# A change to a kernel

A Trainium2 kernel in raw Bass. Each change is traced through the code before it is run; then its result is given, and at the end why.

## The inputs

From the reference program:

~~~python
D_MODEL = 2048
BATCH = 1
SEQ = 256
DEPTH = 1
DEC_BATCH = 8
DEC_SEQ = 4
PAST_LEN = 2048
PAGE_SIZE = 128
N_HEADS = 16
N_KV_HEADS = 4
HEAD_DIM = 64
Q_GROUP = N_HEADS // N_KV_HEADS
ATTN_WIDTH = N_HEADS * HEAD_DIM
KV_WIDTH = N_KV_HEADS * HEAD_DIM
WINDOW = 128
ATTN_BLOCK = 128
ROPE_THETA = 10000.0
POOL_WINDOWS = (2, 4, 8, 16)
N_POOL_GROUPS = 4
POOL_WIDTH = D_MODEL // 2
POOL_GROUP = POOL_WIDTH // N_POOL_GROUPS
POOL_OUT_GROUP = D_MODEL // N_POOL_GROUPS
POOL_HIST = max(POOL_WINDOWS) - 1
IN_WIDTH = ATTN_WIDTH + 2 * KV_WIDTH + POOL_WIDTH + 2 * D_MODEL
PEER_HEADS = 8
N_KEYS = 128
N_EXPERTS = N_KEYS * N_KEYS
D_KEY = 256
HALF_KEY = D_KEY // 2
PEER_TOPK = 16
PEER_CHUNK = 128
ALPHA = (2.0 * DEPTH) ** 0.25
BETA = (8.0 * DEPTH) ** -0.25
LN_EPS = 1e-5
NEG_INF = -1e30
kernel_name = 'hybrid_pool_swa_peer_decode_step'
_drawn_inputs = setup_inputs
def setup_inputs(seed: int = 0) -> dict:
    key = jax.random.key(seed)
    ks = jax.random.split(key, 24)
    f32 = jnp.float32
    buf = min(WINDOW, PAST_LEN)
    nrm = lambda k, shape, scale: jax.random.normal(k, shape, f32) * scale
    return {
        'x_prompt': nrm(ks[0], (BATCH, SEQ, D_MODEL), 1.0),
        'x_sample': nrm(ks[1], (DEC_BATCH, DEC_SEQ, D_MODEL), 1.0),
        'cache_k': nrm(ks[2], (DEC_BATCH, buf, N_KV_HEADS, HEAD_DIM), 1.0),
        'cache_v': nrm(ks[3], (DEC_BATCH, buf, N_KV_HEADS, HEAD_DIM), 1.0),
        'state_pool': nrm(ks[4], (DEC_BATCH, POOL_HIST, POOL_WIDTH), 1.0),
        'w_in': nrm(ks[5], (D_MODEL, IN_WIDTH), D_MODEL ** -0.5),
        'b_in': nrm(ks[6], (IN_WIDTH,), 0.02),
        'attn_sinks': nrm(ks[7], (N_HEADS,), 0.5),
        'w_attn_br': nrm(ks[8], (ATTN_WIDTH, D_MODEL), ATTN_WIDTH ** -0.5),
        'w_pool': nrm(ks[9], (N_POOL_GROUPS, POOL_GROUP, POOL_OUT_GROUP), POOL_GROUP ** -0.5),
        'pool_scale': 1.0 + nrm(ks[10], (N_POOL_GROUPS, POOL_OUT_GROUP), 0.1),
        'w_out': nrm(ks[11], (D_MODEL, D_MODEL), BETA * D_MODEL ** -0.5),
        'ln1_g': 1.0 + nrm(ks[12], (D_MODEL,), 0.02),
        'ln1_b': nrm(ks[13], (D_MODEL,), 0.02),
        'w_query': nrm(ks[14], (D_MODEL, PEER_HEADS * D_KEY), D_MODEL ** -0.5),
        'sub_keys': nrm(ks[15], (PEER_HEADS, 2, N_KEYS, HALF_KEY), HALF_KEY ** -0.5),
        'peer_u': nrm(ks[16], (N_EXPERTS, D_MODEL), D_MODEL ** -0.5),
        'peer_v': nrm(ks[17], (N_EXPERTS, D_MODEL), BETA),
        'ln2_g': 1.0 + nrm(ks[18], (D_MODEL,), 0.02),
        'ln2_b': nrm(ks[19], (D_MODEL,), 0.02),
    }
def setup_inputs(seed=0):
    import zlib
    import numpy as np
    out = dict(_drawn_inputs(seed))
    spreads = {}
    factors = {'b_in': 2.763, 'attn_sinks': 8.0, 'ln2_g': 2.841, 'ln2_b': 2.912}
    for name, (base, spread) in spreads.items():
        noise = np.random.default_rng([zlib.crc32(name.encode()), seed]).standard_normal(out[name].shape)
        drawn = base * np.exp(spread * noise) if base else spread * noise
        out[name] = __import__('jax').numpy.asarray(drawn.astype(out[name].dtype))
    for name, factor in factors.items():
        out[name] = (out[name] * factor).astype(out[name].dtype)
    return out
~~~

## The kernel

This version passes the check below. Parts that the changes do not touch are left out, as marked.

~~~python
from contextlib import ExitStack
import numpy as np
import concourse.bass as bass
from concourse import mybir
F32 = mybir.dt.float32
F32R = mybir.dt.float32r
U32 = mybir.dt.uint32
ALU = mybir.AluOpType
ACT = mybir.ActivationFunctionType
AX_X = mybir.AxisListType.X
P = 128
D = 2048
# ... lines 13 to 15 left out
T = SEQ + NS
# ... lines 17 to 24 left out
PH, NK, HK, TOPK = 8, 128, 128, 16
# ... lines 26 to 29 left out
KT = D // P
HU = KT * P // 2
CH = 3
TC = T // CH
NHALF = 2 * PH
PHASES = {"u": (8, 1), "kv": (4, 1), "q": (8, 1), "gates": (32, 1), "pool": (2, 8), "attn": (8, 2),
          "out": (16, 1), "query": (16, 1), "peer_u": (128, 1), "peer_v": (128, 2)}
UNIT0, OUT0 = {}, {}
_u = _o = 0
for _name, (_n, _k) in PHASES.items():
    UNIT0[_name], OUT0[_name] = _u, _o
    _u += _n
    _o += _n * _k
UNITS = _u
BLOCKS = 16
ACT_EV0 = {"u": 0, "kv": 8, "q": 12, "gates": 20, "query": 52, "peer_u": 68}
DVE_EV0 = {"pool": 0, "attn": 16, "out": 32, "peer_v": 48}
NORM_EV0 = DVE_EV0["out"], DVE_EV0["peer_v"] + 16 * (BLOCKS - 1)
SAMPLE_UNITS = 8
HEAD_UNITS = (32 - SAMPLE_UNITS) // QG
# ... lines 50 to 59 left out
FIRST_UNITS = 4
PIECES = 8
W8 = KT * P // PIECES
ROT = (0, 1, 3, 4)
KEY_BANK = (2, 5)
TW = T + 8
# ... lines 66 to 102 left out
class Tally:
    def __init__(self, sem):
        self.sem, self.base, self.k = sem, 0, 0
    def inc(self, instruction):
        instruction.then_inc(self.sem, 1)
# ... lines 108 to 112 left out
    def stop(self, n):
        assert self.k == self.per, (self.k, self.per)
        self.base, self.k = 0, self.saved + n * self.per
def layer(nc, xT, w_in, w_pool, w_attn, w_out, w_query, keysT, peer_u, peer_v, vecs, consts,
# ... lines 117 to 119 left out
    with ctx:
        def sb(name, shape, dt=F32):
            return ctx.enter_context(nc.sbuf_tensor(name, shape, dt))
        def sem(name):
            return ctx.enter_context(nc.semaphore(name))
# ... lines 125 to 136 left out
        gb = sb("query_of_g_b", [P, 2, 2])
        with (nc.sbuf_tensor("g_stage", [P, 2, P, TG], F32) as gs,
              nc.sbuf_tensor("gate_T", [P, T], F32) as gT,
              nc.sbuf_tensor("gate_hi", [P, T], F32R) as gh,
              nc.sbuf_tensor("gate_lo", [P, T], F32R) as gl):
            pass
        bh = sb("b_hi", [P, KT, TW], F32R)
        bl = sb("b_lo", [P, KT, TW], F32R)
        head = 2 * 4 * T + 2 * 2 * 8 * T
# ... lines 146 to 151 stand in the diff
            assert off + n <= F.shape[1], (off, shape, F.shape)
            ap = F[:, off:off + n]
            names = "abcd"[:len(shape)]
            if len(shape) > 1:
                ap = ap.rearrange(f"p ({' '.join(names)}) -> p {' '.join(names)}",
                                  **dict(zip(names, shape)))
            return ap, off + n
        GG, o_front = carve(0, 32, T)
        RAW2, _ = carve(0, 2, KT * P)
        WH2, WL2 = (t.rearrange("p k t -> p (k t)")[:, 0:2 * KT * P].rearrange("p (u n) -> p u n", u=2)
                    for t in (bh, bl))
# ... lines 163 to 165 left out
        for _ in range(2):
# ... lines 167 to 180 left out
        RT[1], _ = carve(o_front + 8 * (16 + SEQ) + 8 * DB * 20, 4, T)
# ... lines 182 to 186 left out
        VS, o2 = carve(o2, KW)
        SX, o2 = carve(o2, 4, 8)
        QW, o2 = carve(o2, 2, QG, NS)
        PS, o = carve(o_front, 2, 4, P)
        QS, o = carve(o, 2, T)
        SP_, o = carve(o, 4, 2 * WIN)
# ... lines 193 to 202 stand in the diff
        CI, o = carve(o, CH, PH, TOPK)
        X1, o = carve(o, CH, PH, TOPK)
        X2, o = carve(o, CH, PH, TOPK)
        GA, o = carve(o, CH, PH, TOPK)
        I1, o = carve(o, CH, PH, TOPK)
        I2, o = carve(o, CH, PH, TOPK)
        CS1, o = carve(o, CH, PH, 1)
# ... lines 210 to 215 stand in the diff
        I1T, o_ab = carve(max(o, o_ab + 6 * TOKS * P), T)
        I2T, o_ab = carve(o_ab, T)
        GS, o_ab = carve(o_ab, TOKS, P)
        ps = ctx.enter_context(nc.psum_tensor("ps", [P, 8, 512], F32))
        SB4 = ps[:, 2:6, :]
        TB = ps[:, 6, :]
        OB = ps[:, 7, :]
        SUM, SUMSQ = ps[:, 2, 0:T], ps[:, 5, 0:T]
        LNP = (OB[:, 0:T], ps[:, 2, 0:T])
        TMP, RSTD = ps[:, 5, 0:T], TB[:, 0:T]
        STAT = ps[0:TOK3, 3, 0:3], ps[0:TOK3, 4, 0:3]
        S3 = GG[0:TOK3, 29, 128:146].rearrange("p (n c) -> p n c", c=3)
        RP, RP1 = ps[0:TOK3, 4, 3:6], ps[0:TOK3, 4, 6:9]
# ... lines 229 to 233 left out
        def V(name):
            return vec[:, VEC[name][0]:VEC[name][1]]
        loaded = [sem(f"half_loaded_{n}") for n in range(4)]
        hi_ready, lo_ready = sem("hi_ready"), sem("lo_ready")
        outs_done = sem("outs_done")
        ev_act, ev_dve = sem("evicted_by_act"), sem("evicted_by_dve")
        x_loaded = [sem(f"x_loaded_{n}") for n in range(8)]
        w_loaded = [[sem(f"first_w_loaded_{q}_{u}") for u in range(FIRST_UNITS)] for q in range(PIECES)]
        w0_hi, w0_lo = sem("first_w_hi"), sem("first_w_lo")
        vec_in = sem("vec_in")
        x_hi, x_lo = sem("x_hi_ready"), sem("x_lo_ready")
        consts_in, caches_in, state_in, keys_in, x_again = (
            sem(n) for n in ("consts_in", "caches_in", "state_in", "keys_in", "x_again"))
        d_split, k_rope, q_rope = sem("pooled_split"), sem("k_rotated"), sem("q_rotated")
        q_side = sem("sample_q_side_by_side")
        dve = sem("dve_order")
        v_turned, v_copied = sem("v_turned"), sem("v_copied")
        sc_cache, sc_copied, sc_turned = sem("s_cache_scores"), sem("s_scores_copied"), sem("s_scores_turned")
        s_sm, s_exp, s_prob = sem("s_shifted"), sem("s_exp"), sem("s_probs")
        s_pt, s_ptc, s_pv, s_oh, s_ol = (sem(n) for n in (
            "s_probs_turned", "s_probs_copied", "s_pv", "s_o_hi", "s_o_lo"))
        h_q, h_scores, h_sm, h_exp, h_prob = (sem(n) for n in (
            "h_q_staged", "h_scores", "h_shifted", "h_exp", "h_probs"))
        h_pt, h_ptc, h_pv, h_oh, h_ol = (sem(n) for n in (
            "h_probs_turned", "h_probs_copied", "h_pv", "h_o_hi", "h_o_lo"))
        ln_pe, ln_dve, n_aff, n_hi, n_lo = (sem(n) for n in (
            "ln_pe", "ln_dve", "ln_scaled", "h_hi", "h_lo"))
        n_full, y_affine = sem("h_ready"), sem("y_affine_by_dve")
        ln_mean, ln_pcentred = sem("ln_mean"), sem("ln_centred_by_pool")
        ln_centred, ln_var, ln_sqrt, y_normed = (sem(n) for n in (
# ... lines 264 to 270 stand in the diff
        oh_ready, g_ev, g_stored = sem("onehots_ready"), sem("gates_evicted"), sem("gates_stored")
        a_stored = [sem("gelu_stored_0"), sem("gelu_stored_1")]
        blk_in = [sem("block_in_0"), sem("block_in_1")]
        act_ready, y_init = sem("gated_ready"), sem("y_init")
        stored, u_stored, kv_stored = sem("outputs_stored"), sem("u_stored"), sem("kv_stored")
        ones_set = sem("ones_set")
        u_rows, state_set = sem("u_rows_gathered"), sem("pool_state_set")
# ... lines 278 to 280 left out
        def bc(ap, axis, n):
            a = ap.unsqueeze(axis)
# ... lines 283 to 285 left out
        def block_piece(sp, b, s, n, i=None):
            if n < 2:
                dst, src = AB[:, s, 4 * n:4 * n + 4, :].rearrange("p e t -> p (e t)"), \
                    a_dram[bass.ds(2 * b + n, 1)].rearrange("a p n -> p (a n)")
            else:
                w = slice(0, 5) if n == 2 else slice(5, WITH)
                dst, src = GB[:, s, w, :], g_dram[bass.ds(b, 1), :, w, :].rearrange("a p w n -> p (a w) n")
# ... lines 293 to 297 left out
        def gate_bank(j, t):
            return ps[:, 2 + 2 * (j % 2) + t // 2, 256 * (t % 2):256 * (t % 2) + 256].rearrange(
# ... lines 300 to 304 left out
        def o_tiles(t, m, c):
            return t[:, 8:16, c * P:c * P + P].rearrange("p (a b) t -> p a b t", a=2)[
                :, :, bass.ds(m, 1), :].rearrange("p a b t -> p a (b t)")
# ... lines 308 to 312 left out
        def norm_first(ve, own, link, n, take, scale):
            marks, done = {}, NORM_EV0[n]
            def centre(e):
                ve.wait_ge(ev_dve, done + e + 1)
                ve.scalar_tensor_tensor(out=R[:, e, :], in0=TB[:, 0:T], scalar=-float(KT // 2), in1=R[:, e, :],
                                        op0=ALU.mult, op1=ALU.add).then_inc(shifted, 1)
            def centre_ahead(e):
                marks[e] = own.inc(ve.scalar_tensor_tensor(
                    out=R[:, e, :], in0=TB[:, 0:T], scalar=-float(KT // 2) / scale, in1=R[:, e, :],
                    op0=ALU.mult, op1=ALU.add))
            def add_sum(e):
# ... lines 324 to 330 left out
                else:
                    ve.tensor_tensor(SUMF, SUM, R[:, e, :], ALU.add).then_inc(ln_dve, 1)
            def add_square(e):
# ... lines 334 to 338 left out
                if e < KT - 2:
                    ve.tensor_tensor(SUMSQ, SUMSQ, SQ[:, e % 2], ALU.add).then_inc(sq_added, 1)
                else:
                    ve.tensor_tensor(SQF, SUMSQ, SQ[:, e % 2], ALU.add).then_inc(ln_dve, 1)
# ... lines 343 to 345 left out
                    ve.scalar_tensor_tensor(out=bl[:, e, 0:T], in0=R[:, e, :], scalar=V("g1")[:, e:e + 1],
                                            in1=bh[:, e, 0:T].bitcast(F32), op0=ALU.mult, op1=ALU.subtract)\
# ... lines 348 to 354 left out
            ve.tensor_tensor(FIRST, R[:, 0, :], R[:, 1, :], ALU.add).then_inc(ln_dve, 1)
# ... lines 356 to 371 left out
        def norm_tile(act, n, e):
# ... lines 373 to 376 left out
            if n == 0:
                act.activation(bh[:, e, 0:T], R[:, e, :], ACT.Copy, scale=V("g1")[:, e:e + 1]).then_inc(gr_hi, 1)
        def norm_stats(ve, link):
            ve.wait_ge(ln_pe, 2)
            ve.tensor_copy(MEAN, LNP[0]).then_inc(ln_mean, 1)
# ... lines 382 to 392 left out
        def norm_last(ve, link):
            by_pool = [2 * p + j for p in POOL_PAIRS for j in range(2)]
            own_tiles = [e for e in range(KT) if e not in by_pool]
            def affine(e):
                ve.wait_ge(n_aff, KT + e + 1)
                ve.tensor_scalar(R[:, e, :], R[:, e, :], V("g2")[:, e:e + 1], V("b2")[:, e:e + 1],
                                 ALU.mult, ALU.add).then_inc(y_affine, 1)
            def centre(e):
                ve.tensor_tensor(R[:, e, :], R[:, e, :], LNP[0], ALU.subtract).then_inc(ln_centred, 1)
# ... lines 402 to 415 left out
            ve.tensor_tensor(DIAG, bc(ident[0:TOK3, 0:TOK3], 1, 3), bc(RP1, 2, TOK3), ALU.mult).then_inc(ln_dve, 1)
# ... lines 417 to 419 left out
            for e in range(KT):
# ... lines 421 to 424 left out
                ve.tensor_tensor(R[:, e, :], R[:, e, :], RSTD, ALU.mult).then_inc(n_aff, 1)
# ... lines 426 to 429 left out
        def norm_pool(pool):
            pool.wait_ge(ln_mean, 2)
            for p in POOL_PAIRS:
                r = R[:, 2 * p:2 * p + 2, :]
                pool.tensor_tensor(r, r, bc(MEAN, 1, 2), ALU.subtract).then_inc(ln_pcentred, 1)
# ... lines 435 to 449 left out
        def last_sums(pe):
# ... lines 451 to 467 left out
            pe.matmul(RSTD, ONE, DIAG.rearrange("p c t -> p (c t)"), start=True, stop=True).then_inc(ln_pe, 1)
        def values(pe, c, probs):
            for g in range(KVH):
                r = slice(64 * (g % 2), 64 * (g % 2) + 64)
# ... lines 472 to 477 left out
        def _(sp):
# ... lines 479 to 483 left out
            def stream(src, u0, n, first=0):
                with sp.Fori(0, n // 2) as i:
                    for j in range(2):
                        load(src[first + 2 * i + j], u0, i, j)
            for q in range(PIECES):
                x, s = slice(2 * q, 2 * q + 2), slice(W8 * q, W8 * q + W8)
                sp.dma_start(R[:, x, :], xT[:, x, :]).then_inc(x_loaded[q], 16)
                for u in range(FIRST_UNITS):
                    sp.dma_start(first_w(u, raw, RAW2)[:, s], w_in[u, :, s]).then_inc(w_loaded[q][u], 16)
            sp.dma_start(vec[:, :], vecs).then_inc(vec_in, 16)
            for u in (4, 5):
                for h in range(2):
                    sp.wait_ge(w0_lo, FIRST_UNITS * (4 * h + 3) + u - 3)
# ... lines 497 to 500 left out
            stream(w_in, 6, 18, first=6)
# ... lines 502 to 504 left out
            sp.dma_start(KC, kcT).then_inc(caches_in, 16)
            sp.dma_start(VC, vc).then_inc(caches_in, 16)
            stream(w_in, 24, 28, first=24)
            for n in range(2):
                load(w_pool[n], UNIT0["pool"], 0, n)
            stream(w_attn, UNIT0["attn"], 8)
# ... lines 511 to 520 stand in the diff
            for n in range(2):
                sp.wait_ge(a_stored[n], 33)
            for j in range(8):
                load(peer_u[(BLOCKS - 1) * 8 + j], UNIT0["peer_u"] + (BLOCKS - 1) * 8, 0, j)
                block_piece(sp, j // 4, j // 4, j % 4)
            with sp.Fori(0, BLOCKS // 2 - 1) as i:
                for s in range(2):
                    for j in range(8):
                        load(peer_v[16 * i + 8 * s + j], UNIT0["peer_v"] + 8 * s, 8 * i, j)
                        if j < 4:
                            block_piece(sp, 2 * i + s + 2, s, j, i)
            stream(peer_v, UNIT0["peer_v"] + 112, 16, first=112)
# ... lines 533 to 540 left out
        def _(pool):
            def lower_half(j, h, mark):
                pool.wait_ge(hi_ready, mark)
                s = slice(h * HU, h * HU + HU)
                pool.tensor_tensor(wl[:, j, s], raw[:, j, s], wh[:, j, s].bitcast(F32),
                                   ALU.subtract).then_inc(lo_ready, 1)
            def lower(i, j):
                for h in range(2):
# ... lines 549 to 555 stand in the diff
        @block.scalar
        def _(act):
            def hi(phase, i, j):
                units, per = PHASES[phase]
                act.wait_ge(outs_done, OUT0[phase] + (i + j) * per + 1)
                k = (j + 1) % 2
                for h in range(2):
                    act.wait_ge(loaded[2 * k + h], 16 * ((UNIT0[phase] - FIRST_UNITS) // 2 + (j + 1) // 2 + 1) + i * 8)
                    s = slice(h * HU, h * HU + HU)
                    act.activation(wh[:, k, s], raw[:, k, s], ACT.Copy).then_inc(hi_ready, 1)
            def wait_out(phase, n):
                act.wait_ge(outs_done, OUT0[phase] + n + 2)
            def units(phase, n, first, body, step=2):
                with act.Fori(0, n // step) as i:
                    for j in range(step):
                        hi(phase, first + step * i, j)
                        body(first + step * i, j)
# ... lines 573 to 575 left out
            for q in range(PIECES):
                x, s = slice(2 * q, 2 * q + 2), slice(W8 * q, W8 * q + W8)
                act.wait_ge(x_loaded[q], 16)
                act.activation(ah[:, x, :], R[:, x, :], ACT.Copy).then_inc(x_hi, 1)
                for u in range(FIRST_UNITS):
                    act.wait_ge(w_loaded[q][u], 16)
                    act.activation(first_w(u, wh, WH2)[:, s], first_w(u, raw, RAW2)[:, s], ACT.Copy)\
                        .then_inc(w0_hi, 1)
            act.wait_ge(w0_hi, FIRST_UNITS * PIECES)
            act.sem_inc(hi_ready, 2 * FIRST_UNITS)
            act.wait_ge(vec_in, 16)
            def ev_u(i, j, bank=None):
                bank = j if bank is None else bank
                wait_out("u", i + j)
                bias = V("b_in")[:, bass.ds(i + j, 1)]
                act.activation(UP[:, bass.ds(i + j, 1), 16:16 + SEQ], ps[:, bank:bank + 1, 0:SEQ], ACT.Identity,
                               bias=bias)
                act.activation(US[:, bass.ds(i + j, 1), :, 16:20].rearrange("p a b s -> p (a b) s"),
                               ps[:, bank, SEQ:T].rearrange("p (b s) -> p b s", b=DB),
                               ACT.Identity, bias=bias).then_inc(ev_act, 1)
            act.wait_ge(outs_done, 2)
            for h in range(2):
                act.wait_ge(loaded[h], 16)
                s = slice(h * HU, h * HU + HU)
                act.activation(wh[:, 0, s], raw[:, 0, s], ACT.Copy).then_inc(hi_ready, 1)
# ... lines 601 to 607 stand in the diff
                .then_inc(u_rows, 1)
            act.activation(UOUT.rearrange("p (a s) -> p a s", a=8 * DB),
                           US[:, :, :, 16:20].rearrange("p a b s -> p (a b) s"), ACT.Copy).then_inc(u_rows, 1)
            act.wait_ge(x_lo, 8)
            def ev_kv(i, j):
                wait_out("kv", i + j)
                act.activation(R[:, bass.ds(8 + i + j, 1), :], ps[:, j:j + 1, 0:T], ACT.Identity,
                               bias=V("b_in")[:, bass.ds(8 + i + j, 1)]).then_inc(ev_act, 1)
            def ev_q(i, j):
                wait_out("q", i + j)
                act.activation(R[:, bass.ds(i + j, 1), :], ps[:, j:j + 1, 0:T], ACT.Identity,
                               bias=V("b_in")[:, bass.ds(12 + i + j, 1)]).then_inc(ev_act, 1)
            def ev_gate(i, j):
                wait_out("gates", i + j)
                act.activation(GG[:, bass.ds(i + j, 1), :], ps[:, j % 2:j % 2 + 1, 0:T], ACT.Sigmoid,
                               bias=V("b_in")[:, bass.ds(20 + i + j, 1)]).then_inc(ev_act, 1)
# ... lines 624 to 632 left out
            for j in range(SAMPLE_UNITS):
                if j == 0:
                    act.wait_ge(v_turned, 1)
                    act.wait_ge(d_split, PG)
                    act.activation(VN, TB.rearrange("p (a b) -> p a b", a=2), ACT.Copy).then_inc(v_copied, 1)
                    act.activation(VS[0:NS, :], OB[0:NS, 0:KW], ACT.Copy).then_inc(v_copied, 1)
                if j == 3:
                    act.wait_ge(sc_cache, 1)
                    act.activation(CS, ps[:, 2, :].rearrange("p (a b) -> p a b", a=4), ACT.Copy)\
# ... lines 642 to 646 left out
                if j == 6:
                    act.wait_ge(s_pt, 1)
                    act.activation(CS, TB.rearrange("p (a b) -> p a b", a=4), ACT.Copy).then_inc(s_ptc, 1)
                    act.activation(SM[0:NS, 0:2, :].rearrange("p a b -> p (a b)"),
                                   ps[0:NS, 2, :], ACT.Copy).then_inc(s_ptc, 1)
                hi("gates", 0, j)
                if j == 7:
                    act.wait_ge(s_pv, 1)
                    for odd in range(2):
                        act.activation(own_rows(bh, odd), own_cols(odd), ACT.Copy).then_inc(s_oh, 1)
                ev_gate(0, j)
            def attn_out(m, c):
                act.wait_ge(h_pv, 2 * m + c + 1)
                act.activation(o_tiles(bh, m, c), HO[c].rearrange("p (a b) -> p a b", a=2), ACT.Copy)\
                    .then_inc(h_oh, 1)
            with act.Fori(0, QG) as m:
                first = SAMPLE_UNITS + HEAD_UNITS * m
                for j in range(HEAD_UNITS):
# ... lines 665 to 671 left out
                    if j in (3, 4, 5):
# ... lines 673 to 675 left out
                        act.activation(dst, TB.rearrange("p (a b) -> p a b", a=4), ACT.Copy).then_inc(h_ptc, 1)
                    hi("gates", first, j)
                    if j == 5:
                        attn_out(m, 0)
                    ev_gate(first, j)
                attn_out(m, 1)
            act.dma_start(k_shift, k_nat[:, DS:, :]).then_inc(stored, 16)
            act.dma_start(v_shift, vc[DS:, :, :]).then_inc(stored, 16)
            act.dma_start(st_shift, st_nat[:, DS:, :]).then_inc(stored, 16)
            for j in range(2):
                hi("pool", 0, j)
            units("attn", 8, 0, lambda i, j: None)
            for l in range(KT):
# ... lines 689 to 700 stand in the diff
                    act.wait_ge(n_aff, e + 1)
                    act.activation(ah[:, e, :], R[:, e, :], ACT.Identity, scale=g, bias=b).then_inc(n_hi, 1)
                    act.wait_ge(n_hi, e + 1)
                    act.activation(R[:, e, :], R[:, e, :], ACT.Identity, scale=g, bias=b).then_inc(n_full, 1)
            for l in range(1, NHALF):
                hi("query", l - l % 2, l % 2)
                ev_query(l - 1)
            ev_query(NHALF - 1)
            def ev_peer(i, j):
# ... lines 710 to 712 left out
                act.activation(ST[:, j // 4, j % 4, :], ps[:, j % 2, 0:T], ACT.Gelu).then_inc(ev_act, 1)
            def store_half(i, half):
                act.wait_ge(ev_act, ACT_EV0["peer_u"] + 8 * i + 4 * half + 4)
                act.dma_start(a_dram[2 * i + half], ST[:, half, :, :].rearrange("p e t -> p (e t)"))\
                    .then_inc(a_stored[half], 16)
            def store_gates(w, n):
# ... lines 719 to 721 left out
                act.dma_start(g_dram[4 * n:4 * n + 4, :, bass.ds(w, 1), :].rearrange("b p w n -> p b (w n)"),
                              gs[:, bass.ds(w % 2, 1), 32 * n:32 * n + 32, :].rearrange(
# ... lines 724 to 733 left out
            with act.Fori(0, BEFORE - 1) as i:
# ... lines 735 to 737 left out
            with act.Fori(BEFORE - 1, BEFORE + 1) as i:
                peer_block(i)
            with act.Fori(1, WITH) as i:
                peer_block(BEFORE + i, i - 1)
            peer_block(BEFORE + WITH, WITH - 1)
            with act.Fori(BEFORE + WITH + 1, BLOCKS) as i:
                peer_block(i)
            with act.Fori(0, 60) as i:
# ... lines 746 to 756 left out
            act.activation(MEAN, LNP[0], ACT.Copy).then_inc(ln_mean, 1)
            act.wait_ge(ln_var, 2)
            act.activation(S3[:, 2], S3[:, 1], ACT.Sqrt).then_inc(ln_sqrt, 1)
            for e in range(AFFINE):
                act.wait_ge(n_aff, KT + e + 1)
                act.activation(R[:, e, :], R[:, e, :], ACT.Identity, scale=V("g2")[:, e:e + 1],
                               bias=V("b2")[:, e:e + 1]).then_inc(y_normed, 1)
        @block.vector
        def _(ve):
            own = Tally(dve)
            def link(instruction):
                ve.wait_ge(dve, own.inc(instruction))
# ... lines 769 to 773 left out
            for q in range(PIECES):
                x, s = slice(2 * q, 2 * q + 2), slice(W8 * q, W8 * q + W8)
                ve.wait_ge(x_hi, q + 1)
                ve.tensor_tensor(al[:, x, :], R[:, x, :], ah[:, x, :].bitcast(F32), ALU.subtract).then_inc(x_lo, 1)
                for u in range(FIRST_UNITS):
                    ve.wait_ge(w0_hi, FIRST_UNITS * q + u + 1)
                    ve.tensor_tensor(first_w(u, wl, WL2)[:, s], first_w(u, raw, RAW2)[:, s],
                                     first_w(u, wh, WH2)[:, s].bitcast(F32), ALU.subtract).then_inc(w0_lo, 1)
            ve.memset(UP[:, :, 0:16], 0.0).then_inc(state_set, 1)
            ve.wait_ge(state_in, 16)
            ve.tensor_copy(US[:, :, :, 0:16], SIN[:, :, 16:].rearrange("p a (b s) -> p a b s", b=DB))\
                .then_inc(state_set, 1)
# ... lines 786 to 793 stand in the diff
            for g in range(PG):
                t = slice(2 * g, 2 * g + 2)
                src = (UP[:, t], US[:, t])
                for level in range(g + 1):
                    step = 1 << level
                    lo = 2 * step
                    dst = PT[level % 2]
                    ve.tensor_tensor(dst[0][:, :, lo:], src[0][:, :, lo:], src[0][:, :, lo - step:-step], ALU.add)
                    link(ve.tensor_tensor(dst[1][:, :, :, lo:], src[1][:, :, :, lo:],
                                          src[1][:, :, :, lo - step:-step], ALU.add))
                    src = dst
                link(ve.tensor_tensor(src[0][:, :, 16:32], src[0][:, :, 16:32], bc(ratio[:, g, :], 1, 2), ALU.mult))
                w = 1.0 / (2 << g)
                ve.scalar_tensor_tensor(out=PD[:, :, 0:SEQ], in0=src[0][:, :, 16:], scalar=w,
                                        in1=UP[:, t, 16:], op0=ALU.mult, op1=ALU.subtract)
                for k in range(2):
                    last = ve.scalar_tensor_tensor(
                        out=PD[:, k, SEQ:T].rearrange("p (b s) -> p b s", b=DB), in0=src[1][:, k, :, 16:],
                        scalar=w, in1=US[:, 2 * g + k, :, 16:], op0=ALU.mult, op1=ALU.subtract)
                link(last)
                link(ve.tensor_copy(bh[:, t, 0:T], PD))
                ve.tensor_tensor(bl[:, t, 0:T], PD, bh[:, t, 0:T].bitcast(F32), ALU.subtract).then_inc(d_split, 1)
                ve.wait_ge(d_split, g + 1)
            angles = ps[:, 4, 0:T], ps[:, 5, 0:T]
            for bank, name in zip(angles, ("cos", "sin")):
                link(ve.tensor_copy(bank, C(name)))
            def rope(a, b, t0, t1, n, done):
                cos, sin = (bc(t, 1, n) for t in angles)
                ve.tensor_tensor(t0, b, sin, ALU.mult)
                link(ve.tensor_tensor(t1, a, sin, ALU.mult))
                ve.tensor_tensor(a, a, cos, ALU.mult)
                link(ve.tensor_tensor(b, b, cos, ALU.mult))
                ve.tensor_tensor(a, a, t0, ALU.subtract)
                last = ve.tensor_tensor(b, b, t1, ALU.add)
                last.then_inc(done, 1)
            ve.wait_ge(ev_act, 12)
# ... lines 830 to 832 left out
            for n in range(2):
                m = slice(2 * n, 2 * n + 2)
                ve.wait_ge(ev_act, ACT_EV0["q"] + 4 * n + 4)
                rope(qp[:, 0, m], qp[:, 1, m], RT[0][:, m], RT[1][:, m], 2, q_rope)
            def softmax(buf, n, sink, x, shifted):
                link(ve.tensor_reduce(SX[:, 0, x], buf[:, :, 0:n], AX_X, ALU.max))
                link(ve.tensor_tensor(SX[:, 0, x], SX[:, 0, x], sink, ALU.max))
                ve.tensor_tensor(SX[:, 1, x], sink, SX[:, 0, x], ALU.subtract).then_inc(shifted, 1)
                ve.tensor_tensor(buf[:, :, 0:n], buf[:, :, 0:n], bc(SX[:, 0, x], 2, n), ALU.subtract)\
                    .then_inc(shifted, 1)
            def divide(buf, n, x, exped, value, done):
                ve.wait_ge(exped, value)
                link(ve.tensor_reduce(SX[:, 2, x], buf[:, :, 0:n], AX_X, ALU.add))
                link(ve.tensor_tensor(SX[:, 2, x], SX[:, 2, x], SX[:, 1, x], ALU.add))
                link(ve.reciprocal(SX[:, 3, x], SX[:, 2, x]))
                ve.tensor_tensor(buf[:, :, 0:n], buf[:, :, 0:n], bc(SX[:, 3, x], 2, n), ALU.mult)\
# ... lines 849 to 876 left out
            divide(SM, WIN + NS, slice(0, 4), s_exp, 2, s_prob)
            ve.wait_ge(s_oh, 2)
            for odd in range(2):
                ve.tensor_tensor(own_rows(bl, odd), own_cols(odd), own_rows(bh, odd).bitcast(F32), ALU.subtract)\
                    .then_inc(s_ol, 1)
            join_halves(QS, lambda r, half: R[r, half:half + 1, :]).then_inc(h_q, 1)
            with ve.Fori(0, QG) as m:
                own.start(m, 2 * 6)
                sink = V("sink")[:, bass.ds(4 * m, 4)]
                for c, n in ((0, WIN), (1, 2 * WIN)):
                    buf = SM if c == 0 else SP_
                    x = slice(4 * c, 4 * c + 4)
                    ve.wait_ge(h_scores, 2 * m + 3)
                    link(ve.scalar_tensor_tensor(
                        out=buf[:, :, 0:n], in0=SB4[:, :, 0:WIN] if c == 0 else SB4[:, :, WIN:3 * WIN],
                        scalar=SCALE, in1=bc(C("mask")[:, 2 * WIN - n:], 1, 4), op0=ALU.mult, op1=ALU.add))
                    softmax(buf, n, sink, x, h_sm)
                join_halves(QS, lambda r, half: R[r, bass.ds(2 * m + 2 + half, 1), :]).then_inc(h_q, 1)
                for c, n in ((0, WIN), (1, 2 * WIN)):
                    divide(SM if c == 0 else SP_, n, slice(4 * c, 4 * c + 4), h_exp, 4 * m + 2 * c + 2, h_prob)
                for c in range(2):
                    ve.wait_ge(h_oh, 2 * m + c + 1)
                    ve.tensor_tensor(o_tiles(bl, m, c), HO[c].rearrange("p (a b) -> p a b", a=2),
                                     o_tiles(bh, m, c).bitcast(F32), ALU.subtract).then_inc(h_ol, 1)
                own.stop(QG)
            for o in range(16):
                ve.wait_ge(outs_done, OUT0["pool"] + o + 2)
                ve.scalar_tensor_tensor(out=GG[:, o, :], in0=ps[:, ROT[o % 4], 0:T], scalar=V("scale")[:, o:o + 1],
                                        in1=GG[:, o, :], op0=ALU.mult, op1=ALU.mult).then_inc(ev_dve, 1)
            ve.wait_ge(ev_dve, 16)
            with ve.Fori(0, 4) as i:
                own.start(i, 4 * 3)
                for j in range(4):
                    o = 4 * i + j
                    ve.wait_ge(outs_done, OUT0["attn"] + o + 2)
                    m = ps[:, ROT[j]:ROT[j] + 1, 0:T]
                    link(ve.tensor_tensor(m, m, GG[:, bass.ds(16 + o, 1), :], ALU.mult))
                    link(ve.tensor_tensor(m, m, GG[:, bass.ds(o, 1), :], ALU.add))
                    link(ve.tensor_copy(ah[:, bass.ds(o, 1), :], m))
                    ve.tensor_tensor(al[:, bass.ds(o, 1), :], m, ah[:, bass.ds(o, 1), :].bitcast(F32),
                                     ALU.subtract).then_inc(ev_dve, 1)
                own.stop(4)
            ve.wait_ge(x_again, 16)
            def take_out(e):
                ve.wait_ge(outs_done, OUT0["out"] + e + 2)
                ve.scalar_tensor_tensor(out=R[:, e, :], in0=R[:, e, :], scalar=ALPHA, in1=ps[:, e % 2, 0:T],
                                        op0=ALU.mult, op1=ALU.add).then_inc(ev_dve, 1)
            ve.wait_ge(ev_dve, DVE_EV0["attn"] + KT)
            norm_first(ve, own, link, 0, take_out, ALPHA)
            norm_stats(ve, link)
            ve.sem_inc(sc_ev, 2)
            def key_scores_copy(l):
                ve.wait_ge(r_pe, l + 1)
                ve.tensor_copy(SC[:, :, l, :], ps[0:TC, KEY_BANK[l % 2], 0:CH * P].rearrange("p (c n) -> p c n", c=CH))\
                    .then_inc(sc_ev, 1)
# ... lines 932 to 943 stand in the diff
            def h_low(e):
                ve.wait_ge(n_full, e + 2)
                ve.tensor_tensor(al[:, e:e + 2, :], R[:, e:e + 2, :], ah[:, e:e + 2, :].bitcast(F32),
                                 ALU.subtract).then_inc(n_lo, 1)
            for l in range(NHALF):
                if l >= 2:
                    key_scores_copy(l - 2)
# ... lines 951 to 956 stand in the diff
                key_scores_copy(l)
            ve.wait_ge(n_lo, KT // 2)
            ve.tensor_scalar(R[:, :, :], R[:, :, :], ALPHA, None, ALU.mult).then_inc(y_init, 1)
            ve.wait_ge(sc_ev, NHALF + 2)
            def hold(mark):
                ve.wait_ge(dve, mark)
                ve.tensor_copy(tiny[:, 1:2], tiny[:, 0:1])
            def top16(lists):
                def stage(make):
                    for n, (scores, best, index) in enumerate(lists):
                        for c in range(CH):
# ... lines 968 to 975 left out
            for i in range(0, NHALF, 2):
                found = top16([(SC[:, :, l, :], TV[:, :, l, :], names[:, :, l, :]) for l in (i, i + 1)])
# ... lines 978 to 980 left out
            for h in range(0, PH, 2):
                for n in range(2):
                    a, b = (TV[:, :, 2 * (h + n) + half, :] for half in range(2))
                    for c in range(CH):
                        mark = own.inc(ve.tensor_tensor(LS[:, n, c, :].rearrange("p (a b) -> p a b", a=16),
                                                        bc(a[:, c], 2, 16), bc(b[:, c], 1, 16), ALU.add))
                hold(mark)
                found = top16([(LS[:, n], CV[:, :, h + n, :], chosen[:, :, h + n, :]) for n in range(2)])
# ... lines 989 to 991 left out
            ve.tensor_tensor(flat(CV), flat(CV), flat(CS1).broadcast_to([TC, CH * PH, TOPK]), ALU.subtract)\
# ... lines 993 to 998 left out
            iota16 = OB[0:TC, 0:TOPK]
            link(ve.tensor_copy(iota16, C("iota")[0:TC, 0:TOPK]))
            picked = SB4[0:TC].rearrange("p b n -> p (b n)").rearrange("p (m j) -> p m j", j=TOPK)
            for c in range(CH):
                for half, (x, out) in enumerate(((X1, I1), (X2, I2))):
                    e4 = picked.rearrange("p (h k) j -> p h k j", h=PH)
                    ks = bc(bc(iota16, 1, PH), 2, TOPK)
                    link(ve.tensor_tensor(e4, bc(x[:, c], 3, 16), ks, ALU.is_equal))
                    names = TI[:, c].rearrange("p (h s) j -> p s h j", s=2)[:, half]
                    link(ve.tensor_tensor(e4, e4, bc(names, 2, TOPK), ALU.mult))
                    link(ve.tensor_reduce(out[:, c].rearrange("p h k -> p (h k)"), picked, AX_X, ALU.add))
            ve.wait_ge(r_exp, 1)
            link(ve.tensor_reduce(flat(CS1).rearrange("p a b -> p (a b)"), flat(CV), AX_X, ALU.add))
# ... lines 1012 to 1014 left out
            for n, dst in enumerate((I1T, I2T, gT[:, :])):
                ve.wait_ge(r_pe, NHALF + n + 1)
# ... lines 1017 to 1034 left out
            def gate_step(i, j, ahead):
                n = 8 * i + j
                ve.wait_ge(r_pe, NHALF + 3 + n + 1)
# ... lines 1038 to 1046 left out
                ve.tensor_tensor(to[:, :, :, TOKS * j:TOKS * j + TOKS].rearrange("p a e t -> p t (a e)"),
                                 both[:, :, 0, :], GS, ALU.add).then_inc(g_ev, 1)
# ... lines 1049 to 1060 left out
            def gate(s, e):
# ... lines 1062 to 1065 left out
                ve.tensor_tensor(bl[:, 8 * s + e, 0:T], AB[:, s, e, :], bh[:, 8 * s + e, 0:T].bitcast(F32),
                                 ALU.subtract).then_inc(act_ready, 1)
            def take(o, j, i):
                ve.wait_ge(outs_done, OUT0["peer_v"] + i + o + 2)
                ve.tensor_tensor(R[:, j, :], R[:, j, :], ps[:, ROT[(o + 2) % 4], 0:T], ALU.add).then_inc(ev_dve, 1)
# ... lines 1071 to 1090 left out
            def take_last(e):
                ve.wait_ge(outs_done, OUT0["peer_v"] + 16 * (BLOCKS - 1) + e + 2)
                ve.tensor_tensor(R[:, e, :], R[:, e, :], ps[:, ROT[(e + 2) % 4], 0:T], ALU.add).then_inc(ev_dve, 1)
# ... lines 1094 to 1098 left out
        def _(pe):
# ... lines 1100 to 1118 left out
            def unit(phase, evicted, ev0, i, j, mh, ml, m_wait=None):
                pe.wait_ge(evicted, ev0 + i + j - 1)
                product(j % 2, j % 2, FULL, mh, ml, UNIT0[phase] + i + j, m_wait)
# ... lines 1122 to 1131 left out
            def first_products(q, u, m, ready):
                pe.wait_ge(ready, q + 1)
                pe.wait_ge(w0_hi, FIRST_UNITS * q + u + 1)
# ... lines 1135 to 1137 left out
            def first_low(q, u):
                pe.wait_ge(w0_lo, FIRST_UNITS * q + u + 1)
# ... lines 1140 to 1155 left out
            for n in range(4):
                if n >= 2:
                    pe.wait_ge(ev_act, n + 3)
# ... lines 1159 to 1162 left out
            pe.wait_ge(ev_act, 12)
# ... lines 1164 to 1213 left out
            with pe.Fori(0, QG) as m:
                first = SAMPLE_UNITS + HEAD_UNITS * m
                for j in range(HEAD_UNITS):
# ... lines 1217 to 1240 left out
                    gate_unit(first, j)
# ... lines 1242 to 1246 left out
            pe.wait_ge(ev_act, ACT_EV0["gates"] + 32)
            for u in range(2):
                for o in range(8):
# ... lines 1250 to 1253 left out
                    product(ROT[n % 4], u, [(2 * o, 2 * g), (2 * o + 1, 2 * g + 1)], a_op(bh), a_op(bl),
                            UNIT0["pool"] + u)
            def pairs(phase, i, j, mh, ml, first=0):
                for o in range(2):
                    pe.wait_ge(ev_dve, DVE_EV0[phase] + 2 * i + 2 * j + o - 3)
                    product(ROT[(2 * j + o + first) % 4], j % 2, [(8 * o + k, k) for k in range(8)], mh, ml, UNIT0[phase] + i + j)
            pe.wait_ge(h_ol, 2 * QG + 1)
            with pe.Fori(0, 4) as i:
                for j in range(2):
                    pairs("attn", 2 * i, j, lambda k: bh[:, 8 + k, 0:T], lambda k: bl[:, 8 + k, 0:T])
# ... lines 1264 to 1270 left out
            with pe.Fori(2, 8) as i:
                for j in range(2):
                    out_unit(2 * i, j)
            def first_queries(j, ks):
                u = UNIT0["query"] + j
                for n, (w, m) in enumerate(((wh, bh), (wh, bl), (wl, bh))):
                    for k in ks:
                        if j == 0 and n < 2:
                            pe.wait_ge(gr_hi if n == 0 else gr_lo, k + 1)
                        if n != 1 and k % 8 == 0:
                            pe.wait_ge(hi_ready if n == 0 else lo_ready, 2 * u + k // 8 + 1)
                        last = pe.matmul(ps[:, ROT[j], 0:T + 2], w[:, j, k * P:k * P + P], m[:, k, 0:T + 2],
                                         start=(k == 0 and n == 0), stop=(k == KT - 1 and n == 2))
# ... lines 1284 to 1300 stand in the diff
            for j in range(2):
                pe.wait_ge(ev_dve, DVE_EV0["out"] + KT - 1 + j)
                first_queries(j, early)
                if j == 0:
# ... lines 1305 to 1311 stand in the diff
            with pe.Fori(1, 4) as i:
                for j in range(4):
                    q_unit(i, j)
                    key_scores(4 * i + j - 2, j % 2)
            pe.wait_ge(n_hi, KT)
            pe.wait_ge(n_lo, KT // 2)
            def u_unit(i, j, back=0):
                unit("peer_u", ev_act, ACT_EV0["peer_u"] - back, i, j, a_op(ah), a_op(al))
            for j in range(8):
                u_unit(0, j, back=2 if j < 2 else 0)
                if j < 2:
                    key_scores(NHALF - 2 + j, j)
            with pe.Fori(1, BEFORE - 1) as i:
                for j in range(8):
                    u_unit(8 * i, j)
            for j in range(8):
                if j == 6:
                    pe.wait_ge(r_idx, 1)
                    for src, dst in ((I1, ps[:, 4, :]), (I2, ps[:, 5, :]), (GA, ps[:, 6, :])):
                        for c in range(CH):
                            last = pe.transpose(dst[:, c * TC:c * TC + TC],
                                                src[:, c].rearrange("p h k -> p (h k)"), ident[0:TC, 0:TC])
                        last.then_inc(r_pe, 1)
                u_unit(8 * (BEFORE - 1), j)
            with pe.Fori(0, WITH) as i:
# ... lines 1337 to 1348 left out
            with pe.Fori(BEFORE + WITH, BLOCKS) as i:
# ... lines 1350 to 1352 left out
            def v_unit(i, s, j):
                if j == 1:
                    pe.wait_ge(ev_act, ACT_EV0["peer_u"] + 128)
                pairs("peer_v", 16 * i + 8 * s, j,
                      lambda k: bh[:, 8 * s + k, 0:T], lambda k: bl[:, 8 * s + k, 0:T], first=2)
            with pe.Fori(0, BLOCKS // 2 - 1) as i:
# ... lines 1359 to 1363 left out
            with pe.Fori(0, 4) as n:
# ... lines 1365 to 1397 left out
        np.repeat(attn_sinks.reshape(KVH, QG).T, NS, axis=0),
        ln1_g.reshape(KT, P).T, ln1_b.reshape(KT, P).T, ln2_g.reshape(KT, P).T, ln2_b.reshape(KT, P).T], axis=1)
# ... lines 1400 to 1436 left out
~~~

## The check

Each version is built for the chip and then run in the instruction-level simulator with its race detector on. The run must end, and the outputs must be finite and agree with the reference within bounds. A version can fail by a data race, a semaphore race, a deadlock, NaN or inf, wrong values, a read of memory that it has not written, or a refusal by the build. The simulator fills memory that was never written with NaN and refuses most reads of bytes that still belong to an earlier tile. The race detector takes semaphore waits and drains, with what follows from them, as order. Queue order serves between TensorE's matmuls and transposes, except in the row-tile case below; on another engine it does not order a compute instruction's write after an earlier compute instruction's read, whatever the distance. It also counts as data races, when nothing orders them, two engines on one PSUM bank and 32-partition quadrant, reads included; two matmuls from different row tiles of one tiling mode into one bank and quadrant; and two Pool instructions in which different Q7 cores both read or both write the same 16 partitions, the cores being counted from each operand's start partition. A wait on an engine's compute instruction covers its earlier compute instructions. Most reads of SBUF or PSUM bytes last written under another tensor's name are refused, padding included.

## Change 1, to the kernel above

~~~diff
--- before.py
+++ after.py
@@ -146,6 +146,15 @@
         with (nc.sbuf_tensor("arena_head", [P, head], F32),
               nc.sbuf_tensor("onehots", [P, 2, 3, TOKS, P], F32R) as OH):
             pass
+        q_at = 2 * 4 * T + T
+        k_at = 2 * 4 * T + 2 * T + CH * NHALF * P
+        with (nc.sbuf_tensor("arena_to_queries", [P, q_at], F32),
+              nc.sbuf_tensor("query_hi", [P, 2, T], F32R) as QH,
+              nc.sbuf_tensor("query_lo", [P, 2, T], F32R) as QL,
+              nc.sbuf_tensor("arena_to_keys", [P, k_at - q_at - 4 * T], F32),
+              nc.sbuf_tensor("keys_hi", [P, NHALF, P], F32R) as SKH,
+              nc.sbuf_tensor("keys_lo", [P, NHALF, P], F32R) as SKL):
+            pass
         F = sb("F", [P, (212863 - 4 * (6 * KT * P + 3 * KT * T + 2 * KT * TW + VECS + CONSTS + P)) // 4 - 64])
         def carve(off, *shape):
             n = int(np.prod(shape))
@@ -193,10 +202,11 @@
         SQ = GG[:, 26:28, :]
         SUMF, SQF, FIRST, VAR, RS0 = (GG[:, n, :] for n in (22, 23, 24, 25, 28))
         ST, o_st = carve(0, 2, 4, T)
-        QT, o = carve(o_st, 2, T)
-        LS, _ = carve(o, 2, CH, TOPK * TOPK)
-        SC, o = carve(o, CH, NHALF, P)
-        SK, _ = carve(o, NHALF, P)
+        QT, o_q = carve(o_st, T)
+        assert o_q == q_at
+        LS, _ = carve(o_st + 2 * T, 2, CH, TOPK * TOPK)
+        SC, o = carve(o_st + 2 * T, CH, NHALF, P)
+        assert o == k_at
         TV, o = carve(o, CH, NHALF, TOPK)
         TI, o = carve(o, CH, NHALF, TOPK)
         CV, o = carve(o, CH, PH, TOPK)
@@ -210,6 +220,7 @@
         SC, TV, TI, CV, CI, LS, X1, X2, GA, I1, I2, CS1 = (
             t[0:TC] for t in (SC, TV, TI, CV, CI, LS, X1, X2, GA, I1, I2, CS1))
         MEAN, o = carve(o, T)
+        SK, _ = carve(o, NHALF, P)
         AB, o_ab = carve(o_st, 2, 8, T)
         GB, o_ab = carve(o_ab, 2, WITH, 8 * TG)
         assert o_ab == head
@@ -264,7 +275,8 @@
             "ln_centred", "ln_variance", "ln_sqrt", "y_normed"))
         shifted, squared, sq_added = sem("r_shifted"), sem("r_squared"), sem("square_added")
         gr_hi, gr_lo, gb_hi, gb_lo = (sem(n) for n in ("gr_hi", "gr_lo", "g_b_hi", "g_b_lo"))
-        q_normed = sem("query_normed")
+        q_normed, q_low = sem("query_normed"), sem("query_low")
+        sk_hi, sk_lo = sem("keys_hi"), sem("keys_lo")
         sc_ev = sem("key_scores_copied")
         r_pe, r_exp_in, r_exp, r_idx = (sem(n) for n in (
             "route_pe", "route_shifted", "route_exp", "route_choices"))
@@ -511,10 +523,10 @@
             sp.wait_ge(h_pv, 2 * QG)
             sp.wait_ge(kv_stored, 32)
             sp.dma_start(R[:, :, :], xT).then_inc(x_again, 16)
-            stream(w_out, UNIT0["out"], 8)
+            stream(w_out, UNIT0["out"], 4)
             sp.wait_ge(ev_dve, DVE_EV0["attn"] + KT)
             sp.dma_start(SK, keysT).then_inc(keys_in, 16)
-            stream(w_out, UNIT0["out"] + 8, 8, first=8)
+            stream(w_out, UNIT0["out"] + 4, 12, first=4)
             stream(w_query, UNIT0["query"], 16)
             stream(peer_u, UNIT0["peer_u"], (BLOCKS - 1) * 8)
             sp.wait_ge(g_stored, 64 * WITH + 65)
@@ -549,7 +561,16 @@
                     lower_half(j, h, 4 * i + 2 * j + h + 1)
             pool.wait_ge(w0_lo, FIRST_UNITS * PIECES)
             pool.sem_inc(lo_ready, 2 * FIRST_UNITS)
-            with pool.Fori(FIRST_UNITS // 2, UNITS // 2) as i:
+            keys_at = UNIT0["out"] // 2 + 4
+            with pool.Fori(FIRST_UNITS // 2, keys_at) as i:
+                for j in range(2):
+                    lower(i, j)
+            for n in range(2):
+                lower(keys_at, n)
+                pool.wait_ge(sk_hi, n + 1)
+                k = slice(n * NHALF // 2, (n + 1) * NHALF // 2)
+                pool.tensor_tensor(SKL[:, k, :], SK[:, k, :], SKH[:, k, :].bitcast(F32), ALU.subtract).then_inc(sk_lo, 1)
+            with pool.Fori(keys_at + 1, UNITS // 2) as i:
                 for j in range(2):
                     lower(i, j)
             norm_pool(pool)
@@ -601,7 +622,7 @@
             for u in range(FIRST_UNITS):
                 ev_u(u, 0, bank=u)
             units("u", 4, 4, lambda i, j: ev_u(i, j, bank=FIRST_UNITS + j))
-            act.activation(bh[:, :, T:T + 1], V("g1").unsqueeze(2), ACT.Copy).then_inc(gb_hi, 1)
+            act.activation(bh[:, :, T:T + 1], V("g1").unsqueeze(2), ACT.Copy, scale=-1.0).then_inc(gb_hi, 1)
             act.activation(bh[:, :, T + 1:T + 2], V("b1").unsqueeze(2), ACT.Copy).then_inc(gb_hi, 1)
             act.wait_ge(ev_act, 8)
             act.activation(HOUT.rearrange("p (a s) -> p a s", a=8), UP[:, :, 16 + SEQ - HIST:], ACT.Copy)\
@@ -689,12 +710,16 @@
                 hi("out", l - l % 2, l % 2)
                 for e in {4: (0, 1), 5: (2, 3), 6: (4, 5)}.get(l, (l - 1,) if l > 6 else ()):
                     norm_tile(act, 0, e)
+                if l in (5, 6):
+                    act.wait_ge(keys_in, 16)
+                    k = slice((l - 5) * NHALF // 2, (l - 4) * NHALF // 2)
+                    act.activation(SKH[:, k, :], SK[:, k, :], ACT.Copy).then_inc(sk_hi, 1)
             hi("query", 0, 0)
             norm_tile(act, 0, KT - 1)
             norm_act(act)
             def ev_query(l):
                 act.wait_ge(q_normed, l + 1)
-                act.activation(QT[:, l % 2, :], QT[:, l % 2, :], ACT.Identity, scale=-1.0,
+                act.activation(QH[:, l % 2, :], ps[:, ROT[l % 4], 0:T], ACT.Identity,
                                bias=gb[:, l % 2, 1:2]).then_inc(ev_act, 1)
                 for e in h_pair(l):
                     g, b = V("g1")[:, e:e + 1], V("b1")[:, e:e + 1]
@@ -786,8 +811,9 @@
             ve.wait_ge(ev_act, 8)
             for n, name in enumerate(("g1", "b1")):
                 ve.wait_ge(gb_hi, n + 1)
-                ve.tensor_tensor(bl[:, :, T + n:T + n + 1], V(name).unsqueeze(2),
-                                 bh[:, :, T + n:T + n + 1].bitcast(F32), ALU.subtract).then_inc(gb_lo, 1)
+                ve.scalar_tensor_tensor(out=bl[:, :, T + n:T + n + 1], in0=V(name).unsqueeze(2), scalar=(-1.0, 1.0)[n],
+                                        in1=bh[:, :, T + n:T + n + 1].bitcast(F32), op0=ALU.mult, op1=ALU.subtract)\
+                    .then_inc(gb_lo, 1)
             ve.wait_ge(consts_in, 16)
             ve.wait_ge(state_set, 2)
             ratio = C("ratio").rearrange("p (g s) -> p g s", g=PG)
@@ -932,12 +958,15 @@
             def ev_query(l):
                 a = ps[:, ROT[l % 4], :]
                 ve.wait_ge(outs_done, OUT0["query"] + l + 2)
-                if l >= 2:
-                    ve.wait_ge(ev_act, ACT_EV0["query"] + l - 1)
                 link(ve.tensor_copy(gb[:, l % 2, :], a[:, T:T + 2]))
-                link(ve.scalar_tensor_tensor(out=QT[:, l % 2, :], in0=MEAN, scalar=gb[:, l % 2, 0:1],
-                                             in1=a[:, 0:T], op0=ALU.mult, op1=ALU.subtract))
-                ve.tensor_tensor(QT[:, l % 2, :], QT[:, l % 2, :], RSTD, ALU.mult).then_inc(q_normed, 1)
+                link(ve.scalar_tensor_tensor(out=QT, in0=MEAN, scalar=gb[:, l % 2, 0:1],
+                                             in1=a[:, 0:T], op0=ALU.mult, op1=ALU.add))
+                ve.tensor_tensor(a[:, 0:T], QT, RSTD, ALU.mult).then_inc(q_normed, 1)
+            def low_query(l):
+                ve.wait_ge(ev_act, ACT_EV0["query"] + l + 1)
+                ve.scalar_tensor_tensor(out=QL[:, l % 2, :], in0=ps[:, ROT[l % 4], 0:T], scalar=gb[:, l % 2, 1:2],
+                                        in1=QH[:, l % 2, :].bitcast(F32), op0=ALU.add, op1=ALU.subtract)\
+                    .then_inc(q_low, 1)
             def h_tile(e):
                 link(ve.tensor_tensor(R[:, e, :], R[:, e, :], LNP[0], ALU.subtract))
                 ve.tensor_tensor(R[:, e, :], R[:, e, :], RSTD, ALU.mult).then_inc(n_aff, 1)
@@ -951,6 +980,7 @@
                 ev_query(l)
                 for e in h_pair(l):
                     h_tile(e)
+                low_query(l)
                 for e in h_pair(l - 1)[0:1]:
                     h_low(e)
             for l in range(NHALF - 2, NHALF):
@@ -1284,17 +1314,20 @@
                 return last
             def q_unit(i, j):
                 l = 4 * i + j
-                pe.wait_ge(ev_act, ACT_EV0["query"] + l - 3)
+                if not isinstance(i, int) or i:
+                    pe.wait_ge(q_low, l - 3)
                 product(ROT[j], j % 2, FULL, lambda k: bh[:, k, 0:T + 2], lambda k: bl[:, k, 0:T + 2],
                         UNIT0["query"] + l, cols=T + 2)
             def key_scores(l, j):
-                pe.wait_ge(ev_act, ACT_EV0["query"] + l + 1)
+                pe.wait_ge(q_low, l + 1)
                 pe.wait_ge(sc_ev, l + 1)
-                rhs = SK[:, bass.ds(l, 1), :] if not isinstance(l, int) else SK[:, l:l + 1, :]
+                kh, kl = (t[:, l:l + 1, :] if isinstance(l, int) else t[:, bass.ds(l, 1), :] for t in (SKH, SKL))
                 b = KEY_BANK[j]
                 for c in range(CH):
-                    last = pe.matmul(ps[0:TC, b:b + 1, c * P:c * P + P], QT[:, j, c * TC:c * TC + TC], rhs,
-                                     start=True, stop=True)
+                    out, t = ps[0:TC, b:b + 1, c * P:c * P + P], slice(c * TC, c * TC + TC)
+                    pe.matmul(out, QH[:, j, t], kh, start=True, stop=False)
+                    pe.matmul(out, QL[:, j, t], kh, start=False, stop=False)
+                    last = pe.matmul(out, QH[:, j, t], kl, start=False, stop=True)
                 last.then_inc(r_pe, 1)
             early, late = range(KT - 2), range(KT - 2, KT)
             pe.wait_ge(gb_lo, 2)
@@ -1305,7 +1338,7 @@
                     norm_sums(pe)
             for j in range(2):
                 first_queries(j, late).then_inc(outs_done, 1)
-            pe.wait_ge(keys_in, 16)
+            pe.wait_ge(sk_lo, 2)
             for j in range(2):
                 q_unit(0, 2 + j)
                 key_scores(j, j)
~~~

### Trace

1. Inventory, in diff order.
 - Names QH, QL, SKH and SKL are taken over the arena. q_at and k_at place them.
 - QT shrinks to one T. LS and SC are carved at `o_st + 2 * T`. SK moves behind MEAN.
 - Semaphores q_low, sk_hi and sk_lo are added.
 - SP splits w_out into 4 and 12 units around the key load.
 - Pool's loop is cut at keys_at for the SKL halves.
 - ACT negates g1 in bh, writes SKH at l = 5 and 6, and writes QH from PSUM.
 - Vector negates g1 in bl, normalises the query in PSUM, and writes QL in low_query.
 - PE waits on q_low, makes three matmuls per key-score chunk, and waits on sk_lo.

2. Sizes. T = 256 + 32 = 288, TC = 96, NHALF = 16, KT = 16, o_st = 2*4*288 = 2304 words. QT is 2304 to 2592, and q_at = 8*288 + 288 = 2592, so the first assert holds. k_at = 2304 + 576 + 3*16*128 = 2880 + 6144 = 9024, and SC ends there, so the second assert holds too.

3. Do the named tensors lie where the carves expect? They follow "arena_to_queries" of q_at words, and F begins where that filler began, as in the arena_head block. QH is 2*288 words, 2592 to 3168. QL is 3168 to 3744. The filler of 9024 - 2592 - 1152 = 5280 words ends at 9024, where SKH runs to 11072 and SKL to 13120. The byte offsets 10368 and 36096 are multiples of 32, so no padding shifts them.

4. Does SC stay clear of QH and QL? `SC, o = carve(o_st + 2 * T, CH, NHALF, P)` starts at 2880. QH slot 0 is 2592 to 2880, which is clear. QH slot 1 is 2880 to 3168, and QL is 3168 to 3744. Thus SC[c=0, l=0] is 2880 to 3008, exactly the first 128 columns of QH slot 1 on partitions 0 to 95. SC[0, 1] is 3008 to 3136, again in QH slot 1. SC[0, 2] is 3136 to 3264, across the end of QH and the start of QL slot 0. SC[0, 6] ends at 3776. The asserts test only q_at and k_at and say nothing of this overlap, which holds whatever the omitted constants are.

5. Are the lifetimes disjoint anyway? Vector at l = 0 runs ev_query(0) and low_query(0); at l = 1, ev_query(1) and low_query(1). ACT wrote QH slot 1 for l = 1 before ev_act reached the value that low_query(1) waits for. At l = 2 Vector runs key_scores_copy(0): `ve.wait_ge(r_pe, l + 1)` with value 1, then the write of SC[:, :, 0, :], words 2880 to 3008 for c = 0.
 PE's order is q_unit(0, 2), key_scores(0, 0), q_unit(0, 3), key_scores(1, 1). The last reads `QH[:, j, t]` with j = 1 and t = 0:96, 96:192 and 192:288, that is from word 2880.

6. What could order key_scores(1) against that copy?
 - Its waits are q_low >= 2, given by low_query(1) before the copy, and sc_ev >= 2, given by `ve.sem_inc(sc_ev, 2)` before the loop. The copy itself is the increment to 3.
 - In the other direction the copy waits on r_pe >= 1, which is key_scores(0) only.
 - q_unit(0, 3) has no q_low wait at i = 0; its product needs the split weights of query unit 3. ACT gives the high half with hi("query", 2, 1), after ev_query(1), which needs q_normed >= 2; that also precedes the copy. Pool's lower half follows that high half and waits on nothing from the copy.
 So nothing printed orders Vector's write of 2880 to 3008 with PE's read of the same bytes. The omitted lines of `product` concern unit weights and outs_done; nothing printed hints at sc_ev there.

7. What else follows? If the copy lands first, as is likely since q_unit(0, 3) has 48 matmuls between, the matmul reads bytes last written under F's name. Later, ACT's QH write for l = 3 covers SC[0, 0], so top16 would read bytes named query_hi and the scores would be lost. These are the same overlap seen again.

8. Is the key staging sound before that? TV, TI, seven 384-word arrays and CS1 (24) give 9024 + 1536 + 2688 + 24 = 13272 for MEAN; SK is 13560 to 15608. SKL ends at 13120, short of MEAN. SKH overlaps GG tile 31 (8928 to 9216), last read by attn's o = 15; SP waits for `ev_dve, DVE_EV0["attn"] + KT` before the load, and ACT waits for keys_in, so that is ordered. TV overlays SKH, but top16 starts after `sc_ev, NHALF + 2`. F's bound rests on VECS and CONSTS, whose values are not printed.

9. Can the key split deadlock? UNIT0["out"] = 62, keys_at = 35, so Pool waits for sk_hi between out units 8, 9 and beyond. ACT gives the marks after hi("out", 5) and hi("out", 6), which need only earlier units; SP sends the keys after out unit 3 and attn's evictions. This moves.

10. The query arithmetic: -g in bh and bl gives -g·W for column T, so mean*(-gW) + a, times RSTD, plus bias, is the right sign. Vector and ACT may write and read fp32 PSUM. Is bank ROT[l % 4] handed over? ACT waits for q_normed, Vector for ev_act, and PE's next use for q_low >= l - 3. The removed ev_act wait over gb is covered by low_query's ev_act wait, and single QT is protected the same way, since q_normed follows its read. The PSUM group uses start only on its first matmul, one chunk completing before the next opens; the PSUM page of the Trainium skill says that is when clearing the bits is harmless.

11. Weighing. The split of keys and the PSUM handovers hold. The placement of SC over QH slot 1 and QL does not. Its first meeting is key_scores_copy(0) against key_scores(1), unordered on every schedule. The foreign-name read at that same matmul depends on which comes first in time. The forecast is a data race, with a refused read as the nearest rival.

Verdict before the run: it fails with a data race (chance of passing: 4 in 100).

### Result

The version failed with a data race.

~~~text
RaceCondition: Single-core race (core 0)
WRITE(F) without proper synchronization with prior op READ(query_hi) which is DVE instruction #436, but this WRITE is only synchronized with DVE instructions through #435.
Prior Instruction I-3487 : DVE TensorScalarPtr wait:S[evicted_by_act]>=54 out=[dt.float32r@query_lo_set+288:[[576, 128], [1, 288]]] in=[dt.float32@ps_set+512:[[4096, 128], [1, 288]], dt.float32@query_of_g_b_set+3:[[4, 128], [1, 1]], dt.float32@query_hi_set+288:[[576, 128], [1, 288]]] op0=AluOpType.add reverse0=False op1=AluOpType.subtract reverse1=False apply_transpose=False is_tensor_scalar_addr=False is_scalar_tensor_tensor=True is_tensor_tensor_scan=False negate_second_output=False  update:S[query_low]++1
Current Instruction I-3489 : DVE TensorCopy wait:S[route_pe]>=1 out=[dt.float32@F_set+2880:[[15975, 96], [2048, 3], [1, 128]]] in=[dt.float32@ps_set+1024:[[4096, 96], [1, 384]]]  update:S[key_scores_copied]++1
~~~

## Trying a fix

Step 4 found the overlap. `query_hi_set+288` is QH slot 1, words 2880 to 3168, read by DVE #436, `low_query(1)`. `F_set+2880` is SC, written by `key_scores_copy(0)`, ordered only through #435. SC must begin after QL, at 3744; SK must then move to fit F's 15975.

~~~diff
--- before.py
+++ after.py
@@ -148,5 +148,5 @@
             pass
         q_at = 2 * 4 * T + T
-        k_at = 2 * 4 * T + 2 * T + CH * NHALF * P
+        k_at = q_at + 4 * T + CH * NHALF * P
         with (nc.sbuf_tensor("arena_to_queries", [P, q_at], F32),
               nc.sbuf_tensor("query_hi", [P, 2, T], F32R) as QH,
@@ -205,6 +205,6 @@
         QT, o_q = carve(o_st, T)
         assert o_q == q_at
-        LS, _ = carve(o_st + 2 * T, 2, CH, TOPK * TOPK)
-        SC, o = carve(o_st + 2 * T, CH, NHALF, P)
+        LS, _ = carve(q_at + 4 * T, 2, CH, TOPK * TOPK)
+        SC, o = carve(q_at + 4 * T, CH, NHALF, P)
         assert o == k_at
         TV, o = carve(o, CH, NHALF, TOPK)
@@ -221,5 +221,5 @@
             t[0:TC] for t in (SC, TV, TI, CV, CI, LS, X1, X2, GA, I1, I2, CS1))
         MEAN, o = carve(o, T)
-        SK, _ = carve(o, NHALF, P)
+        SK, _ = carve(0, NHALF, P)
         AB, o_ab = carve(o_st, 2, 8, T)
         GB, o_ab = carve(o_ab, 2, WITH, 8 * TG)
~~~

SC takes 3744 to 9888, clear of QH and QL. SKH and SKL end at 13984, below MEAN at 14136 to 14424. SK at its old place would end at 16472, past 15975; at 0 to 2048 it covers gate tiles dead after attn, and ST comes later. The new risks are a left-out buffer in 13120 to 13984 or in the low gate tiles, and faults in the query handovers that the race hid. A pass is more likely than not. Chance of passing: 77 in 100.

The patched version passed the check.

The pass confirms that SC behind QL removes the reported race, and that nothing in the simulator still needs the words now under SK or the shifted SKH and SKL; the version was not run on a chip. It cures the fault by separating the bytes, adds no wait, and keeps the change. SC and the arrays from TV to MEAN carved behind it begin 864 words later, and SK goes to the front of the arena. LS moved too, though no run shows that it had to. The forecast's left-out buffer stayed a guess.

## Why change 1 failed

The deciding rule is the check's: Vector's queue order does not order a write after an earlier read. Before the change the query lay in QT, wholly below SC, so no wait was needed.

The overlap does harm whatever the timing of this pair: after the copy, ACT's `ev_query(3)` writes over SC[0, 0] before top16 reads it, which gives wrong scores (from the code, not run).

The trace in hindsight. The forecast was right. Step 4 decided it by finding SC over QH slot 1 and QL.

Step 11 is false: "Its first meeting is key_scores_copy(0) against key_scores(1)". The reported meeting is between `low_query(1)`'s read and the same copy, both on Vector; step 6 looked only at PE. The PE pair is unordered too by the printed lines, but it is not the one named.

The message's row of 15975 words settles step 8's doubt about F's bound: in the failing version SK ends at 15608. The patched version settles, in the simulator, the key split, the sign of g1 and the bank handovers of steps 9 and 10. Its pass is not evidence for SK's old place, which it left. Step 6 leaned partly on the left-out body of `product`. Its sentence "ACT gives the high half with hi("query", 2, 1), after ev_query(1)" is also false: `hi` fills slot `k = (j + 1) % 2`, that is unit i + j + 1, so query unit 3 is split by `hi("query", 2, 0)`, which ACT issues before `ev_query(1)`. The conclusion stands, since that split does not wait for the copy either.

To carry over. When named tensors are laid over a carved arena, compare every word range with each carve live at the same time, since asserts on the two ends leave the middle untested. Then list same-engine reads that precede the overlapping write as well as those of other engines.
